# A change to a kernel

A Trainium2 kernel in raw Bass. Each change is traced through the code before it is run; then its result is given, and at the end why.

## The inputs

From the reference program:

~~~python
D_MODEL = 1024
BATCH = 1
SEQ = 256
DEPTH = 2
GRID_W = 64
CTX_LEN = 256
D_MIX = D_MODEL
HEAD_DIM = 64
ATT_W = D_MIX // 2
N_HEADS = ATT_W // HEAD_DIM
N_KV_HEADS = 2
GQA_GROUP = N_HEADS // N_KV_HEADS
KV_W = N_KV_HEADS * HEAD_DIM
CONV_W = D_MIX // 4
FOUR_W = D_MIX - ATT_W - CONV_W
FOUR_HEADS = 4
FOUR_HEAD_DIM = FOUR_W // FOUR_HEADS
CONV_K = 31
WINDOW = 128
BLOCK = 128
ROPE_BASE = 10000.0
EPS = 1e-6
NEG_INF = -1e30
SPLITS = (ATT_W, KV_W, KV_W, ATT_W, CONV_W, CONV_W, CONV_W, FOUR_W, FOUR_W)
IN_W = ATT_W + 2 * KV_W + ATT_W + 3 * CONV_W + 2 * FOUR_W
DEPTH_2 = 1
ROPE_THETA = 10000.0
RMS_EPS = 1e-6
Q_BLOCK = 128
A_HEADS = 8
A_KV_HEADS = 2
IDX_HEADS = 4
IDX_DIM = 64
TOPK_MAX = 256
B_PATTERNS = ((128, 1), (512, 4), (2048, 16))
B_N_GROUPS = 3
B_HEADS = 8
MEM_LEN = 256
M_HEADS = 4
M_HEAD_DIM = 128
BRANCH_WIDTH = 512
N_BRANCHES = 3
MOE_GROUPS = 4
EXPERTS_PER_GROUP = 4
N_EXPERTS = 16
MOE_TOPK = 2
EXPERT_HIDDEN = 512
IN_WIDTH = 6212
def setup_inputs(seed=0):
    out = dict(first_inputs(seed))
    for name, value in second_inputs(seed + 1).items():
        if name != "x":
            out[name + "_2"] = value
    return out
def setup_inputs(seed=0):
    import zlib
    import numpy as np
    out = dict(_drawn_inputs(seed))
    spreads = {}
    factors = {'attn_sink': 8.0,
     'conv_b': 3.333,
     'conv_ln_g': 4.75,
     'conv_ln_b': 3.989,
     'b_four': 4.503,
     'g_mem_2': 8.0,
     'b_gate_2': 2.725,
     'b_group_2': 29.84,
     'b_sub_2': 43.792,
     'g_final_2': 7.774,
     'g_ffn_2': 6.942}
    for name, (base, spread) in spreads.items():
        noise = np.random.default_rng([zlib.crc32(name.encode()), seed]).standard_normal(out[name].shape)
        drawn = base * np.exp(spread * noise) if base else spread * noise
        out[name] = jnp.asarray(drawn.astype(out[name].dtype))
    for name, factor in factors.items():
        out[name] = (out[name] * factor).astype(out[name].dtype)
    return out
~~~

## The kernel

This version passes the check below. Parts that the changes do not touch are left out, as marked.

~~~python
from contextlib import ExitStack
import numpy as np
import concourse.bass as bass
from concourse import mybir
ALU = mybir.AluOpType
ACT = mybir.ActivationFunctionType
AX = mybir.AxisListType
F32 = mybir.dt.float32
P = 128
D = 1024
KT = D // P
SEQ = 256
TT = SEQ // P
DEPTH = 2
# ... lines 15 to 21 left out
CB, CA, KK, VV, QQ, FU, GA, GC, GF = 0, 2, 4, 5, 6, 10, 12, 16, 18
IN1 = 20
AQ, AK, AV, IQ, IK, BQ, BK, BV, MQ = 0, 4, 5, 6, 8, 9, 21, 33, 45
IN2 = 49
MK, MV = IN2, IN2 + 4
# ... lines 27 to 33 stand in the diff
SLOTS = 6
BASE = PADDED // UNIT
PAIR_UNITS = 12
# ... lines 37 to 72 left out
def constants():
# ... lines 74 to 108 left out
    for t in range(TT):
# ... lines 110 to 112 left out
        ks = np.arange(P * (t + 1))[None, :]
# ... lines 114 to 118 left out
def build(nc, w_stream, x_in, mem_in, cols_in, wfour_in, wsmall_in, c0_in, c1_in, c2_in, out):
    ctx = ExitStack()
    with ctx:
        def sb(name, shape):
            return ctx.enter_context(nc.sbuf_tensor(name, shape, F32))
        def sem(name):
            return ctx.enter_context(nc.semaphore(name))
        ring = sb("ring", [P, SLOTS, UNIT, KT * P])
        X = sb("X", [P, 2, KT, SEQ])
        H = sb("H", [P, 2, KT, SEQ])
        PR = sb("PR", [P, 2 * IN1, SEQ])
        UN = sb("UN", [P, 4352])
        Y = sb("Y", [P, 16, SEQ])
# ... lines 132 to 139 left out
        S = sb("S", [P, 3, 772])
        PT = sb("PT", [P, 3, 768])
        SQ = sb("SQ", [P, 2, 512])
# ... lines 143 to 153 left out
        P1 = PR.rearrange("p (t s) n -> p t s n", s=2)
        YB = Y.rearrange("p (t s) n -> p t s n", s=2)
        U = UN[:, 0:1144].rearrange("p (t s n) -> p t s n", t=2, s=2)
        CV = UN[:, 1144:2168].rearrange("p (t s n) -> p t s n", t=2, s=2)
        FT = UN[:, 2168:3192].rearrange("p (t n) -> p t n", t=4)
        VT = UN[:, 3192:3704].rearrange("p (t n) -> p t n", t=4)
        H1 = H.rearrange("p s k n -> p (s k n)")
        CS = H1[:, 0:2048].rearrange("p (f s n) -> p f s n", f=2, s=2)
        FF = H1[:, 2048:3072].rearrange("p (f s n) -> p f s n", f=2, s=2)
        BVT = UN[:, 0:3072].rearrange("p (t n) -> p t n", t=TT)
        AVT = UN[:, 3072:3328].rearrange("p (t n) -> p t n", t=TT)
        MVT = UN[:, 3328:4352].rearrange("p (t n) -> p t n", t=TT)
        X1 = X[:, 1, :, :].rearrange("p k n -> p (k n)")
        DS = X1[:, 0:512].rearrange("p (t n) -> p t n", t=TT)
        MA = X1[:, 512:1024].rearrange("p (t n) -> p t n", t=TT)
        RL = X1[:, 1024:2048].rearrange("p (h n) -> p h n", h=4)
        E1 = PR.rearrange("p t n -> p (t n)")
# ... lines 171 to 191 left out
        aux = [ctx.enter_context(nc.psum_tensor(f"aux{i}", [P, 512], F32)) for i in range(2)]
        sc = ctx.enter_context(nc.psum_tensor("sc", [P, 2, 1024], F32))
# ... lines 194 to 196 left out
        aside_in = [sem(f"aside_in{i}") for i in range(3)]
        unit_in = [sem(f"unit_in{i}") for i in range(SLOTS)]
        unit_free = sem("unit_free")
        cols_in_s, c0_in_s, x_in_s, consts_in, mem_in_s, c2_in_s, out_s = (
            sem(n) for n in ("cols_in", "c0_in", "x_in", "consts_in", "mem_in", "c2_in", "out_stored"))
        lin_ready, lin_taken = sem("lin_ready"), sem("lin_taken")
# ... lines 203 to 209 stand in the diff
        roped, conv_done, conv_sq, conv_norm, conv_act = (
            sem(n) for n in ("roped", "conv_done", "conv_sq", "conv_norm", "conv_act"))
        idx_mask, merged, gains_ready = sem("idx_mask"), sem("merged"), sem("gains_ready")
        NORMS = ["l0", "l1", "fin1", "mix", "mem", "ffn", "fin2"]
        normed = {n: sem(f"normed_{n}") for n in NORMS}
        shifted = {n: sem(f"shifted_{n}") for n in ("l0", "l1")}
        route_a, route_b, places_from = sem("route_logits"), sem("route_exp"), sem("places_from")
        rows_turned = sem("rows_turned")
        (e_first, e_third, e_silu, e_hidden, e_turned, e_hid_in, e_gathered, e_te_in, e_y, e_y_lo, e_y_hi, e_sel, e_sw,
         e_swt, e_swt_in, e_out, e_added, pairs_in) = (sem(n) for n in (
             "e_first", "e_third", "e_silu", "e_hidden", "e_turned", "e_hid_in", "e_gathered", "e_te_in", "e_y", "e_y_lo",
             "e_y_hi", "e_sel", "e_sw", "e_swt", "e_swt_in", "e_out", "e_added", "pairs_in"))
        def col(name, i=0, n=1):
            a = COL[name][0] + i
            return cols[:, a:a + n]
        def t0(name):
            return c0[:, slice(*C0[name])]
        def t1(name):
# ... lines 228 to 235 stand in the diff
            found = []
            for s in range(2 if layer == 0 else 1):
                for j in range(4):
                    for t in range(TT):
                        c = slice(t * P, (t + 1) * P)
                        for g, rows in enumerate(HALVES):
                            if s == 0:
                                ks, mask, chunks = [P1[rows, KK, :, :].rearrange("p s n -> p (s n)")], t1(f"band{t}"), range(4)
                            else:
# ... lines 245 to 251 stand in the diff
                         [AVT[:, x, rows] for x in range(t + 1)], (rows, slice(0, P)), HD ** -0.5,
                         to=Y[:, j, t * P:(t + 1) * P])
                    for j in range(4) for t in range(TT) for rows in HALVES]
        def branch_b():
            return [item(None, [PR[rows, AT[BK] + 4 * g + j, 0:P * (t + 1)] for g in range(3)], t2(f"dil{t}"),
                         [BVT[:, x, (4 * g + j) * P + rows.start:(4 * g + j) * P + rows.stop]
                          for g in range(3) for x in range(t + 1)],
                         (rows, slice(0, P)), HD ** -0.5, to=Y[:, 4 + j, t * P:(t + 1) * P],
                         qs=[PR[rows, AT[BQ] + 4 * g + j, t * P:(t + 1) * P] for g in range(3)])
                    for j in range(4) for t in range(TT) for rows in HALVES]
        def branch_m():
            return [item(PR[:, AT[MQ] + h, t * P:(t + 1) * P], [PR[:, AT[MK] + h, :]], t2("zero"),
                         [MVT[:, x, h * P:(h + 1) * P] for x in range(TT)], (slice(0, P), slice(t * P, (t + 1) * P)), P ** -0.5,
                         to=Y[:, 8 + h, :])
# ... lines 266 to 274 left out
        turn = {}
# ... lines 276 to 279 left out
        def _(pe):
            mm, tr = nc.tensor.matmul, nc.tensor.transpose
            at = {"lin": 0, "aux": 0, "block": 0, "sq": 0, "owed": 0, "open": 0}
            def lin_bank(key=None):
                n = at["lin"]
                if n >= 2:
                    pe.wait_ge(lin_taken, n - 1)
                at["lin"] += 1
                if key is not None:
                    turn[key] = n
                return lin[n % 2]
# ... lines 291 to 298 left out
            def frees(m):
                if at["owed"]:
                    at["owed"] -= 1
                    m.then_inc(unit_free, 1)
# ... lines 303 to 308 left out
            def block_of_weights():
                b = at["block"]
                at["block"] += 1
                u = b // UNIT
                if b % UNIT == 0:
# ... lines 314 to 328 stand in the diff
                    pe.wait_ge(sq_ready, at["sq"] * KT + k + 1)
                    m = mm(bank[:, 0:ns * SEQ], t0("ones_d"), SQ[:, k % 2, 0:ns * SEQ], start=k == 0, stop=k == KT - 1)
                    m.then_inc(lin_ready if k == KT - 1 else sq_used, 1)
                at["sq"] += 1
            def ada_rows(layer, r):
                bank = lin_bank(("ada", layer, r))
                for half in range(2):
                    w = [unit_of_weights() for _ in range(3)]
                    for k in range(4):
                        for j in range(3):
                            m = mm(bank[32 * j:32 * j + 2, :], SC[:, 4 * half + k, :], w[j][:, k, :],
                                   start=half == 0 and k == 0, stop=half == 1 and k == 3)
                            if k == 3 and (half == 0 or j < 2):
                                m.then_inc(unit_free, 1)
                            elif k < 3:
# ... lines 344 to 350 stand in the diff
                for j in range(3):
                    if j:
                        pe.wait_ge(rows_turned, 2 * layer + j)
                    q = slice(32 * j, 32 * j + 2)
# ... lines 355 to 361 stand in the diff
            def rotate(key, src, n_done):
                pe.wait_ge(lin_taken, n_done + 1)
                mm(aux_bank(("rot", key))[:, 0:SEQ], cb[:, 0:P], src, start=True, stop=True).then_inc(aux_ready, 1)
            def turn_tile(key, n_done, v, n):
                pe.wait_ge(lin_taken, n_done + 1)
                bank = aux_bank(("turn", key))
# ... lines 368 to 374 stand in the diff
                        it, s = items[i], scored_first[name] + i
                        if s >= 2:
                            pe.wait_ge(scores_taken, s - 1)
                        a = 0
                        for q, k in zip(it["qs"], it["ks"]):
                            m = mm(sc[:, s % 2, a:a + k.shape[-1]], q, k, start=True, stop=True, skip_group_check=True)
                            a += k.shape[-1]
                        m.then_inc(scores_ready, 1)
                    if 2 <= i < len(items) + 2:
                        it, g = items[i - 2], first[name] + i - 2
                        pe.wait_ge(probs_scaled, g + 1)
                        nk = it["w"] // P
                        for j in range(nk):
                            if j % 4 == 0:
                                bank = lin_bank()
                            m = tr(bank[:, j % 4 * P:(j % 4 + 1) * P], S[:, g % 3, 1 + j * P:1 + (j + 1) * P], t0("ident"))
                            if j % 4 == 3 or j == nk - 1:
                                m.then_inc(lin_ready, 1)
                        T_LAST[g] = at["lin"] - 1
                    if i >= 4 and i % 2 == 0:
                        pair, g = items[i - 4:i - 2], first[name] + i - 4
                        pe.wait_ge(lin_taken, T_LAST[g + 1] + 1)
                        V_TURN[g] = V_TURN[g + 1] = at["aux"]
                        bank = aux_bank()
                        nk = len(pair[0]["vs"])
                        turns = [(x, j) for j in range(nk) for x in range(2)]
                        for x, j in turns if pair[0]["bank"][0] != pair[1]["bank"][0] else sorted(turns):
# ... lines 402 to 407 stand in the diff
            ada_rows(0, 0)
# ... lines 409 to 422 stand in the diff
                    product(bank[:, 0:n], (lambda k: H[:, 0:2, k, :]) if both else (lambda k: H[:, 0, k, :]),
                            (lambda k: pe.wait_ge(shifted[L], 2 * k + 2)) if t == 0 else None).then_inc(lin_ready, 1)
                    if later:
                        later()
                        later = None
                    if layer == 0 and t == KK:
                        pe.wait_ge(consts_in, 3 * 16)
                    if t == KK or QQ <= t < FU:
                        later = lambda t=t: rotate((L, t), P1[:, t, 0, :], turn[L, t])
# ... lines 432 to 441 stand in the diff
                for t in range(2):
                    m = mm(bank[:, 0:n], t0("ones_c"), CV[:, t, 0:ns, :], start=t == 0, stop=t == 1)
                m.then_inc(aux_ready, 1)
                pe.wait_ge(aux_taken, turn["turn", (L, FU + 1)] + 1)
                for s in range(ns):
                    for f in range(2):
# ... lines 448 to 450 left out
                        m.then_inc(aux_ready, 1)
# ... lines 452 to 455 left out
                m.then_inc(lin_ready, 1)
                for f in range(2):
                    pe.wait_ge(aux_taken, turn[L, "dft", ns - 1, f] + 1)
                    bank = aux_bank((L, "mix", f))
                    mm(bank[:, 0:n], t1("bc"), CS[:, f, 0:ns, 0:256], start=True, stop=False)
                    mm(bank[:, 0:n], t1("bs"), CS[:, f, 0:ns, 256:512], start=False, stop=True).then_inc(aux_ready, 1)
                pe.wait_ge(aux_taken, turn[L, "mix", 1] + 1)
                for t in range(2):
                    bank = aux_bank((L, "four", t))
                    for f in range(2):
                        m = mm(bank[:, 0:n], wfour[:, layer, f, t * P:(t + 1) * P], FF[:, f, 0:ns, :], start=f == 0, stop=f == 1)
                    m.then_inc(aux_ready, 1)
# ... lines 468 to 478 stand in the diff
                        (lambda k: pe.wait_ge(normed["mem"], k + 1)) if t == MK else None).then_inc(lin_ready, 1)
            memory(MK)
# ... lines 481 to 485 left out
            later, v, ropes = None, 0, 5 * DEPTH
            for t in [MV, MV + 1, MV + 2, MV + 3] + list(range(IN2)):
# ... lines 488 to 493 left out
                if later:
                    later()
                    later = None
                if t == 0:
                    pe.wait_ge(c2_in_s, 16)
                if t == AV or BV <= t < MQ or t >= MV:
                    later = lambda t=t, v=v: turn_tile(("in2", t), turn["in2", t], v, TT)
                    v += 1
                elif t < MQ:
                    later = lambda t=t: rotate(("in2", t), PR[:, AT[t], :], turn["in2", t])
                    ropes += 1
                if t == BQ:
# ... lines 506 to 510 left out
                    m.then_inc(aux_ready, 1)
                if t == BQ + 2:
                    pe.wait_ge(roped, 5 * DEPTH + 8)
                    for tt in range(TT):
                        s, w = IDX_TURN + tt, P * (tt + 1)
                        pe.wait_ge(scores_taken, s - 1)
                        for h in range(4):
                            r = slice(h % 2 * HD, h % 2 * HD + HD)
                            a = h % 2 * 512 + h // 2 * w
                            m = mm(sc[:, s % 2, a:a + w], PR[r, AT[IQ] + h // 2, tt * P:(tt + 1) * P],
                                   PR[r, AT[IK], 0:w], start=True, stop=True, skip_group_check=True)
                        m.then_inc(scores_ready, 1)
# ... lines 523 to 534 stand in the diff
                    w = block_of_weights()
                    for i in range(2):
                        bank = aux_bank(("branch", 2 * mp + i, b))
                        for k in range(4):
                            m = mm(bank[:, 0:SEQ], w[:, 4 * i + k, :], Y[:, 4 * b + k, :], start=k == 0, stop=k == 3)
                            if k < 3:
                                frees(m)
                        m.then_inc(aux_ready, 1)
            for t in range(KT):
                bank = aux_bank(("out2", t))
                product(bank[:, 0:SEQ], lambda k: H[:, 1, k, :],
                        (lambda k: pe.wait_ge(merged, k + 1)) if t == 0 else None).then_inc(aux_ready, 1)
# ... lines 547 to 694 left out
        def _(act):
            fn = nc.scalar.activation
            at = {"lin": 0, "sq": 0}
            def take():
                n = at["lin"]
                at["lin"] += 1
                act.wait_ge(lin_ready, n + 1)
                return lin[n % 2]
            def warm_up(f):
                fn(warm[:, :], col("eps"), f)
            def squares(name, src, ns, ready, between=None):
                warm_up(ACT.Sqrt)
                for k in range(KT):
                    ready(k)
                    if k == 2 and between:
                        between()
                    if k >= 2:
                        act.wait_ge(sq_used, (KT - 1) * at["sq"] + k - 1)
# ... lines 713 to 719 stand in the diff
                    if i >= 2:
                        it, g = items[i - 2], first[name] + i - 2
                        if g >= 3:
                            act.wait_ge(aux_ready, V_TURN[g - 3] + 1)
                        for a in range(0, it["w"], 512):
                            b = min(a + 512, it["w"])
                            fn(PT[:, g % 3, a:b], take()[:, 0:b - a], ACT.Copy).then_inc(lin_taken, 1)
                    if i < len(items):
                        it, g = items[i], first[name] + i
                        act.wait_ge(bias_ready, g + 1)
                        lo = 1
                        if it["sink"] is not None:
                            sinks += 1
                            act.wait_ge(sink_in, sinks)
                            lo = 0
# ... lines 735 to 749 stand in the diff
            for layer in range(DEPTH):
                L = f"l{layer}"
# ... lines 752 to 762 stand in the diff
                    act.dma_start(wsmall[:, :, :], wsmall_in).then_inc(consts_in, 16)
                for k in range(KT):
                    for s in range(2):
                        act.wait_ge(normed[L], 2 * k + s + 1)
                        fn(H[:, s, k, :], H[:, s, k, :], ACT.Identity, bias=MOD[:, layer, k, s:s + 1]).then_inc(shifted[L], 1)
# ... lines 768 to 774 stand in the diff
                        if v >= 2:
                            act.wait_ge(aux_ready, turn["turn", (L, FU + v - 3 if v > 2 else VV)] + 1)
# ... lines 777 to 788 stand in the diff
                act.wait_ge(conv_norm, layer + 1)
                for t in range(2):
                    v_ = CV[:, t, 0:ns, :]
# ... lines 792 to 798 stand in the diff
            squares("fin1", lambda k: X[:, 0, k, :], 1, lambda k: act.wait_ge(aux_taken, turn["l1", "out", k] + 1),
                    lambda: memory_keys(0))
            act.dma_start(cb[:, 0:N_C2], c2_in).then_inc(c2_in_s, 16)
# ... lines 802 to 805 left out
            for t in list(range(MV, MV + 4)) + list(range(IN2)):
                bank = take()[:, 0:SEQ]
                if t in turned:
                    if v >= 2:
                        act.wait_ge(aux_ready, turn["turn", ("in2", turned[v - 2])] + 1)
                    fn(SQ[:, v % 2, 0:SEQ], bank, ACT.Copy).then_inc(lin_taken, 1)
# ... lines 812 to 821 stand in the diff
                for half in range(2):
                    fn(TK[:, tt, 512 * half:512 * half + 512], take()[:, :], ACT.Copy).then_inc(lin_taken, 1)
            act.wait_ge(route_a, 1)
            fn(RF["e"], RF["d"], ACT.Exp).then_inc(route_b, 1)
            act.wait_ge(pairs_in, 1)
            n_pairs = act.value_load(NP[0:1, 0:1], min_val=PAIRS, max_val=PAIRS * PASSES)
            def gathered(n):
                for half in range(2):
                    act.wait_ge(e_gathered, 2 * n + half + 1)
                    fn(TE[:, 4 * half:4 * half + 4, :].rearrange("p k n -> p (k n)"), sc[:, 0, half * 512:(half + 1) * 512],
                       ACT.Copy).then_inc(e_te_in, 1)
# ... lines 833 to 859 left out
                    nc.gpsimd.tensor_copy(S[:, g % 3, 0:1], SK[:, it["sink"]:it["sink"] + 1]).then_inc(sink_in, 1)
        @block.vector
        def _(dve):
            v = nc.vector
            at = {"aux": 0, "step": 0}
            def step(ins):
                at["step"] += 1
                ins.then_inc(dve_step, 1)
                return at["step"]
            def after(n):
                dve.wait_ge(dve_step, n)
            def take(key=None):
                n = at["aux"]
                assert key is None or turn[key] == n, (key, turn[key], n)
                at["aux"] += 1
                dve.wait_ge(aux_ready, n + 1)
                return aux[n % 2]
# ... lines 877 to 905 left out
            def attention(name):
                items = STAGES[name]
                for i in range(len(items) + 4):
                    if i < len(items):
                        it, s, g = items[i], scored_first[name] + i, first[name] + i
                        if g >= 3:
                            dve.wait_ge(lin_ready, T_LAST[g - 3] + 1)
                        dve.wait_ge(scores_ready, s + 1)
                        w, st = it["w"], ST[:, g % 4, :]
                        most = SK[:, it["sink"]:it["sink"] + 1] if it["sink"] is not None else -3e38
                        v.tensor_tensor_reduce(out=S[:, g % 3, 1:1 + w], in0=sc[:, s % 2, 0:w], in1=it["mask"], scale=1.0,
                                               scalar=most, op0=ALU.add, op1=ALU.max, accum_out=st[:, 0:1]).then_inc(scores_taken, 1)
                        dve.wait_ge(scores_taken, s + 1)
                        v.tensor_scalar(st[:, 1:2], st[:, 0:1], -it["scale"], None, ALU.mult).then_inc(bias_ready, 1)
                    if 1 <= i <= len(items):
                        it, g = items[i - 1], first[name] + i - 1
                        st, p = ST[:, g % 4, :], S[:, g % 3, 1:1 + it["w"]]
                        dve.wait_ge(probs_ready, g + 1)
                        after(step(v.reciprocal(st[:, 3:4], st[:, 2:3])))
                        v.tensor_scalar(p, p, st[:, 3:4], None, ALU.mult).then_inc(probs_scaled, 1)
# ... lines 926 to 935 stand in the diff
            for layer in range(DEPTH):
                L = f"l{layer}"
                ns = 2 if layer == 0 else 1
                n = ns * SEQ
# ... lines 940 to 943 left out
                dve.wait_ge(lin_taken, turn[L, CA + 1] + 1)
# ... lines 945 to 949 left out
                def conv(n_taps):
                    for _ in range(min(n_taps, len(taps))):
# ... lines 952 to 956 left out
                        else:
                            ins = v.scalar_tensor_tensor(out=CV[:, t, 0:ns, :], in0=u, scalar=w, in1=CV[:, t, 0:ns, :],
# ... lines 959 to 977 left out
                for t in range(2):
                    ins = v.tensor_tensor(CV[:, t, 0:ns, :], CV[:, t, 0:ns, :], bank[:, 0:n].rearrange("p (s n) -> p s n", s=ns), ALU.subtract)
                ins.then_inc(aux_taken, 1)
                dve.wait_ge(aux_taken, at["aux"])
                for t in range(2):
                    ins = v.tensor_tensor(SQ[:, t, 0:n].rearrange("p (s n) -> p s n", s=ns), CV[:, t, 0:ns, :], CV[:, t, 0:ns, :], ALU.mult)
                ins.then_inc(conv_sq, 1)
                for s in range(ns):
                    for f in range(2):
                        v.tensor_copy(CS[:, f, s, :], take((L, "dft", s, f))[:, :]).then_inc(aux_taken, 1)
                dve.wait_ge(lin_taken, turn[L, "var"] + 1)
                after(step(v.reciprocal(RI[:, 0:n], RS[:, 0:n])))
                for t in range(2):
                    ins = v.tensor_tensor(CV[:, t, 0:ns, :], CV[:, t, 0:ns, :], RI[:, 0:n].rearrange("p (s n) -> p s n", s=ns), ALU.mult)
# ... lines 992 to 1009 stand in the diff
                for t in range(KT):
                    bank = take((L, "out", t))
                    for s in range(ns):
                        ins = v.scalar_tensor_tensor(out=X[:, s, t, :], in0=bank[:, s * SEQ:(s + 1) * SEQ],
                                                     scalar=MOD[:, layer, 2 * KT + t, s:s + 1], in1=X[:, s, t, :],
                                                     op0=ALU.mult, op1=ALU.add)
                    ins.then_inc(aux_taken, 1)
                    if layer == 1:
                        v.scalar_tensor_tensor(out=H[:, 1, t, :], in0=X[:, 1, t, :], scalar=col("g_mem", t), in1=RI[:, 0:SEQ],
                                               op0=ALU.mult, op1=ALU.mult).then_inc(normed["mem"], 1)
# ... lines 1020 to 1025 left out
            for t in list(range(MV, MV + 4)) + list(range(IN2)):
                key = ("in2", t)
                if t == AV:
                    v.tensor_copy(AVT[:, :, :], take(("turn", key))[:, 0:SEQ].rearrange("p (t n) -> p t n", t=TT)).then_inc(aux_taken, 1)
# ... lines 1030 to 1065 left out
                if t == BQ + 1 + TOPK // 8:
                    for tt in range(TT):
                        w = P * (tt + 1)
                        after(step(v.tensor_scalar(MA[:, tt, 0:w], DS[:, tt, 0:w], GONE, NEG, ALU.not_equal, ALU.mult)))
                        ins = v.tensor_tensor(MA[:, tt, 0:w], MA[:, tt, 0:w], t2(f"causal{tt}"), ALU.add)
                        if tt == 0:
                            step(ins)
                    ins.then_inc(idx_mask, 1)
                    dve.wait_ge(idx_mask, 1)
            attention("abm")
# ... lines 1076 to 1090 stand in the diff
            plain("ffn", X[:, 0], H[:, 0], "g_ffn")
            def link(ins):
                after(step(ins))
            step(v.memset(PX[:, :, :], -1.0))
# ... lines 1095 to 1098 left out
            v.tensor_copy(RT[0:20, 0, :], take("logits")[0:20, 0:SEQ]).then_inc(aux_taken, 1)
            v.tensor_tensor(RF["logits"], take("route")[:, 0:40].rearrange("p (t n) -> p t n", t=TT),
                            col("b_route", 0, 40).rearrange("p (t n) -> p t n", t=TT), ALU.add).then_inc(aux_taken, 1)
# ... lines 1102 to 1194 left out
def kernel(**inputs):
# ... lines 1196 to 1204 left out
    aq, ak, av, iq, ik, iw, bq, bk, bv, mq = (np.arange(o[i], o[i + 1]) for i in range(10))
    in2 = np.concatenate([aq[grouped], ak, av, iq, ik, ik, bq, bk, bv, mq])
    def units(*blocks):
# ... lines 1208 to 1214 stand in the diff
              tiles_of(a["w_mem_kv_2"][0], 8), tiles_of(a["w_in_2"][0][:, in2], IN2)]
    gates = tiles_of(a["w_gate_2"][0], ADA)
    branches = [pairs_of(a["w_branch_2"][0, b][grouped] if b == 0 else a["w_branch_2"][0, b]) for b in range(3)]
    for mp in range(4):
        stream += [gates[b * KT + t][None] for t in (2 * mp, 2 * mp + 1) for b in range(3)]
# ... lines 1220 to 1266 left out
~~~

## The check

Each version is built for the chip and then run in the instruction-level simulator with its race detector on. The run must end, and the outputs must be finite and agree with the reference within bounds. A version can fail by a data race, a semaphore race, a deadlock, NaN or inf, wrong values, a read of memory that it has not written, or a refusal by the build. The simulator fills memory that was never written with NaN and refuses most reads of bytes that still belong to an earlier tile.

## Change 1, to the kernel above

~~~diff
--- before.py
+++ after.py
@@ -27,7 +27,10 @@
 AT = {AQ + i: i for i in range(5)} | {IQ + i: 5 + i for i in range(3)} | {BQ + i: 8 + i for i in range(24)} \
     | {MQ + i: 32 + i for i in range(4)} | {MK + i: 36 + i for i in range(4)}
 ADA = 24
-ADA_1 = (7, 13)
+GATES = IN1 - GA
+PER_STEP = (2, 4)
+ADA_STEPS = (15, 23)
+MIX_ORDER = (4, 5, 6, 7, 0, 1, 2, 3)
 N_HEAD_BLOCKS = DEPTH * (ADA + IN1 + KT) + IN2 + 8 + ADA + 12 + KT
 PADDED = N_HEAD_BLOCKS + N_HEAD_BLOCKS % 2
 UNIT = 2
@@ -203,7 +206,8 @@
         aux_ready, aux_taken = sem("aux_ready"), sem("aux_taken")
         scores_ready, scores_taken = sem("scores_ready"), sem("scores_taken")
         bias_ready, probs_ready, sink_in = (sem(n) for n in ("bias_ready", "probs_ready", "sink_in"))
-        probs_scaled = sem("probs_scaled")
+        fill_ready, fill_taken, gates_act, gated = (sem(n) for n in ("fill_ready", "fill_taken", "gates_act", "gated"))
+        probs_scaled, gates_in = sem("probs_scaled"), sem("gates_in")
         silu_c, sinks_ready, pads_ready = sem("silu_c"), sem("sinks_ready"), sem("pads_ready")
         sq_ready, sq_used = sem("sq_ready"), sem("sq_used")
         dve_step = sem("dve_step")
@@ -228,8 +232,11 @@
             return cb[:, slice(*C1[name])]
         def t2(name):
             return cb[:, slice(*C2[name])]
-        def item(q, ks, mask, vs, bank, scale, sink=None, to=None, gate=None, qs=None):
-            return dict(qs=qs or [q], ks=ks, mask=mask, vs=vs, bank=bank, scale=scale, sink=sink, to=to, gate=gate,
+        GATE_STEPS = (2, 5, 8, 11, 14, 17)
+        def GT(t, b):
+            return H[:, 1, 2 + 3 * t + b, :] if t < 2 else PR[:, 3 * t + b, :]
+        def item(q, ks, mask, vs, bank, scale, sink=None, to=None, qs=None):
+            return dict(qs=qs or [q], ks=ks, mask=mask, vs=vs, bank=bank, scale=scale, sink=sink, to=to,
                         w=sum(k.shape[-1] for k in ks))
         HALVES = [slice(0, HD), slice(HD, P)]
         def layer_items(layer):
@@ -245,7 +252,7 @@
                                 ks, mask, chunks = [P1[rows, KK, 1, :]], t1("band0")[:, 256:512], (2, 3)
                             found.append(item(P1[rows, QQ + j, s, c], ks, mask, [VT[:, x, rows] for x in chunks],
                                               (rows, slice(0, P)), HD ** -0.5, layer * HEADS + j + 4 * g,
-                                              YB[:, j, s, c], P1[:, GA + j, s, c]))
+                                              YB[:, j, s, c]))
             return found
         def branch_a():
             return [item(PR[rows, AT[AQ] + j, t * P:(t + 1) * P], [PR[rows, AT[AK], 0:P * (t + 1)]], MA[:, t, 0:P * (t + 1)],
@@ -314,15 +321,36 @@
                     pe.wait_ge(unit_in[u % SLOTS], 16 * (u // SLOTS + 1))
                     at["owed"], at["open"] = at["owed"] + at["open"], 1
                 return ring[:, u % SLOTS, b % UNIT, :].rearrange("p (k m) -> p k m", m=P)
-            def product(dst, rhs, wait_k=None):
+            def product(dst, rhs, wait_k=None, order=range(KT)):
                 w = block_of_weights()
-                for k in range(KT):
+                for n, k in enumerate(order):
                     if wait_k:
-                        wait_k(k)
-                    m = mm(dst, w[:, k, :], rhs(k), start=k == 0, stop=k == KT - 1)
-                    if k < KT - 1:
+                        wait_k(n)
+                    m = mm(dst, w[:, k, :], rhs(k), start=n == 0, stop=n == KT - 1)
+                    if n < KT - 1:
                         frees(m)
                 return m
+            filling = {}
+            def fill(layer, i):
+                t, k0 = divmod(i * PER_STEP[layer], KT)
+                ns = 2 - layer
+                if t < GATES:
+                    n = GATES * layer + t
+                    if k0 == 0:
+                        if n >= 2:
+                            pe.wait_ge(fill_taken, n - 1)
+                        filling["w"] = block_of_weights()
+                    for k in range(k0, k0 + PER_STEP[layer]):
+                        m = mm(sc[:, t % 2, 512:512 + ns * SEQ], filling["w"][:, k, :], H[:, 0:ns, k, :],
+                               start=k == 0, stop=k == KT - 1)
+                        if k < KT - 1:
+                            frees(m)
+                        else:
+                            m.then_inc(fill_ready, 1)
+                if layer == 0 and i in ADA_STEPS:
+                    ada_rows(1, ADA_STEPS.index(i))
+                if layer == 0 and i == ADA_STEPS[1] + 3:
+                    ada_turned(1, SQ)
             def mean_square(name, ns):
                 bank = lin_bank(name)
                 for k in range(KT):
@@ -344,7 +372,7 @@
                                 frees(m)
                 m.then_inc(lin_ready, 1)
                 at["owed"] += 1
-            def ada_turned(layer):
+            def ada_turned(layer, rows):
                 for r in range(2):
                     pe.wait_ge(lin_taken, turn["ada", layer, r] + 1)
                 bank = lin_bank(("mod", layer))
@@ -355,7 +383,7 @@
                     for r in range(2):
                         for c in range(4):
                             t = 12 * r + 4 * j + c
-                            m = tr(bank[:, 2 * t:2 * t + 2], S[q, r, 1 + c * P:1 + (c + 1) * P], t0("ident")[q, 32 * j:32 * j + 2])
+                            m = tr(bank[:, 2 * t:2 * t + 2], rows[q, r, c * P:(c + 1) * P], t0("ident")[q, 32 * j:32 * j + 2])
                     if j < 2:
                         m.then_inc(rows_turned, 1)
                 m.then_inc(lin_ready, 1)
@@ -368,7 +396,7 @@
                 for j in range(n):
                     m = tr(bank[:, j * P:(j + 1) * P], SQ[:, v % 2, j * P:(j + 1) * P], t0("ident"))
                 m.then_inc(aux_ready, 1)
-            def attention(name):
+            def attention(name, between):
                 items = STAGES[name]
                 for i in range(len(items) + 3):
                     if i < len(items):
@@ -402,6 +430,7 @@
                             m = mm(bank[pair[x]["bank"]], pair[x]["vs"][j], PT[:, (g + x) % 3, j * P:(j + 1) * P],
                                    start=j == 0, stop=j == nk - 1)
                         m.then_inc(aux_ready, 1)
+                    between(i)
             def attended(name):
                 pe.wait_ge(aux_taken, V_TURN[first[name] + len(STAGES[name]) - 1] + 1)
             pe.wait_ge(silu_c, 1)
@@ -409,14 +438,14 @@
             pe.wait_ge(c0_in_s, 16)
             mean_square("l0", 2)
             ada_rows(0, 1)
-            ada_turned(0)
+            ada_turned(0, S)
             for layer in range(DEPTH):
                 L = f"l{layer}"
                 ns = 2 if layer == 0 else 1
                 if layer:
                     mean_square(L, 2)
                 later, v = None, 0
-                for t in range(IN1):
+                for t in range(GA):
                     both = layer == 0 or t in (KK, VV)
                     n = 512 if both else 256
                     bank = lin_bank((L, t))
@@ -432,10 +461,7 @@
                     elif t == VV or FU <= t < GA:
                         later = lambda t=t, v=v: turn_tile((L, t), turn[L, t], v, 4 if t == VV else ns * TT)
                         v += 1
-                    if layer == 0 and t in ADA_1:
-                        ada_rows(1, ADA_1.index(t))
-                    if layer == 0 and t == IN1 - 1:
-                        ada_turned(1)
+                later()
                 n = ns * SEQ
                 pe.wait_ge(conv_done, layer + 1)
                 bank = aux_bank((L, "mean"))
@@ -468,11 +494,12 @@
                 if layer == 1:
                     mean_square("mem", 1)
                 pe.wait_ge(roped, 5 * (layer + 1))
-                attention(L)
-                attended(L)
+                attention(L, lambda i: fill(layer, i))
                 for t in range(KT):
                     bank = aux_bank((L, "out", t))
-                    product(bank[:, 0:n], lambda k: YB[:, k, 0:ns, :]).then_inc(aux_ready, 1)
+                    product(bank[:, 0:n], lambda k: YB[:, k, 0:ns, :],
+                            (lambda n: pe.wait_ge(gated, KT * layer + n + 1)) if t == 0 else None,
+                            MIX_ORDER).then_inc(aux_ready, 1)
             def memory(t):
                 bank = lin_bank(("in2", t))
                 product(bank[:, 0:SEQ], lambda k: H[:, 1, k, :],
@@ -523,12 +550,14 @@
             pe.wait_ge(roped, ropes)
             pe.wait_ge(aux_taken, turn["turn", ("in2", MQ - 1)] + 1)
             pe.wait_ge(idx_mask, 1)
-            attention("abm")
+            def gate(t, b):
+                bank = lin_bank(("gate", t, b))
+                product(bank[:, 0:SEQ], lambda k: H[:, 0, k, :]).then_inc(lin_ready, 1)
+            attention("abm", lambda i: gate(*divmod(GATE_STEPS.index(i), 3)) if i in GATE_STEPS else None)
             for mp in range(4):
-                for t in (2 * mp, 2 * mp + 1):
+                for t in (2 * mp, 2 * mp + 1) if mp else ():
                     for b in range(3):
-                        bank = lin_bank(("gate", t, b))
-                        product(bank[:, 0:SEQ], lambda k: H[:, 0, k, :]).then_inc(lin_ready, 1)
+                        gate(t, b)
                 if mp == 0:
                     attended("abm")
                 for b in range(3):
@@ -713,7 +742,7 @@
                     fn(SQ[:, k % 2, 0:ns * SEQ], src(k), ACT.Square).then_inc(sq_ready, 1)
                 at["sq"] += 1
                 fn(RS[:, 0:ns * SEQ], take()[:, 0:ns * SEQ], ACT.Sqrt, bias=col("eps")).then_inc(lin_taken, 1)
-            def attention(name):
+            def attention(name, between):
                 items = STAGES[name]
                 sinks = sum(x["sink"] is not None for n_, its in STAGES.items() for x in its if first[n_] < first[name])
                 for i in range(len(items) + 2):
@@ -735,15 +764,26 @@
                         p = S[:, g % 3, lo:1 + it["w"]]
                         fn(p, p, ACT.Exp, bias=ST[:, g % 4, 1:2], scale=it["scale"],
                            accum_out=ST[:, g % 4, 2:3]).then_inc(probs_ready, 1)
+                    between(i)
+            def fill(layer, i):
+                t, k = divmod((i + 1) * PER_STEP[layer], KT)
+                if k == 0 and t <= GATES:
+                    act.wait_ge(fill_ready, GATES * layer + t)
+                    fn(P1[:, GA + t - 1, 0:2 - layer, :], sc[:, (t - 1) % 2, 512:512 + (2 - layer) * SEQ],
+                       ACT.Copy).then_inc(fill_taken, 1)
+                if layer == 0 and i in ADA_STEPS:
+                    ada_rows(SQ, ADA_STEPS.index(i))
+                if layer == 0 and i == ADA_STEPS[1] + 3:
+                    ada_turned(1)
             act.dma_start(cols[:, :], cols_in).then_inc(cols_in_s, 16)
             act.dma_start(c0[:, :], c0_in).then_inc(c0_in_s, 16)
             act.wait_ge(cols_in_s, 16)
             fn(SC.rearrange("p k s -> p (k s)"), col("c", 0, 16), ACT.Silu).then_inc(silu_c, 1)
-            def ada_rows(r):
+            def ada_rows(rows, r):
                 bank = take()
                 for j in range(3):
                     q = slice(32 * j, 32 * j + 2)
-                    m = fn(S[q, r, 1:513], bank[q, :], ACT.Copy)
+                    m = fn(rows[q, r, 0:512], bank[q, :], ACT.Copy)
                 m.then_inc(lin_taken, 1)
             def ada_turned(layer):
                 fn(MOD[:, layer, :, :].rearrange("p t s -> p (t s)"), take()[:, 0:2 * ADA], ACT.Copy).then_inc(lin_taken, 1)
@@ -752,11 +792,11 @@
                 ns = 2 if layer == 0 else 1
                 last = (lambda k: None) if layer == 0 else (lambda k: act.wait_ge(aux_taken, turn["l0", "out", k] + 1))
                 if layer == 0:
-                    ada_rows(0)
+                    ada_rows(S, 0)
                     act.wait_ge(x_in_s, 16)
                 squares(L, lambda k: X[:, 0:2, k, :], 2, last)
                 if layer == 0:
-                    ada_rows(1)
+                    ada_rows(S, 1)
                     ada_turned(0)
                     act.dma_start(cb[:, :], c1_in).then_inc(consts_in, 16)
                     act.dma_start(wfour[:, :, :, :], wfour_in).then_inc(consts_in, 16)
@@ -768,7 +808,7 @@
                 if layer == 1:
                     act.dma_start(X[:, 1, :, :], mem_in).then_inc(mem_in_s, 16)
                 v = 0
-                for t in range(IN1):
+                for t in range(GA):
                     n = 2 if layer == 0 or t in (KK, VV) else 1
                     bank = take()[:, 0:n * SEQ]
                     if t == VV or FU <= t < GA:
@@ -777,12 +817,8 @@
                         fn(SQ[:, v % 2, 0:n * SEQ], bank, ACT.Copy).then_inc(lin_taken, 1)
                         v += 1
                     else:
-                        f = ACT.Sigmoid if t < CA else ACT.Silu if t >= GA else ACT.Copy
+                        f = ACT.Sigmoid if t < CA else ACT.Copy
                         fn(P1[:, t, 0:n, :], bank, f).then_inc(lin_taken, 1)
-                    if layer == 0 and t in ADA_1:
-                        ada_rows(ADA_1.index(t))
-                    if layer == 0 and t == IN1 - 1:
-                        ada_turned(1)
                 n = ns * SEQ
                 warm_up(ACT.Sqrt)
                 fn(RS[:, 0:n], take()[:, 0:n], ACT.Sqrt, bias=col("eps")).then_inc(lin_taken, 1)
@@ -792,7 +828,11 @@
                     fn(v_, v_, ACT.Silu, bias=col(f"ln_b{layer}", t), scale=col(f"ln_g{layer}", t)).then_inc(conv_act, 1)
                 if layer == 1:
                     squares("mem", lambda k: X[:, 1, k, :], 1, lambda k: act.wait_ge(mem_in_s, 16))
-                attention(L)
+                attention(L, lambda i: fill(layer, i))
+                act.wait_ge(fill_taken, GATES * (layer + 1))
+                for k in MIX_ORDER:
+                    g = P1[:, GA + k, 0:ns, :]
+                    fn(g, g, ACT.Silu).then_inc(gates_act, 1)
             def memory_keys(j):
                 for t in (MK + j, MK + j + 1):
                     fn(PR[:, AT[t], :], take()[:, 0:SEQ], ACT.Copy).then_inc(lin_taken, 1)
@@ -812,10 +852,16 @@
                     v += 1
                 else:
                     fn(PR[:, AT[t], :], bank, ACT.Copy).then_inc(lin_taken, 1)
-            attention("abm")
+            attention("abm", lambda i: fn(GT(*divmod(GATE_STEPS.index(i), 3)), take()[:, 0:SEQ], ACT.Copy).then_inc(lin_taken, 1)
+                      if i in GATE_STEPS else None)
+            act.wait_ge(lin_taken, turn["gate", 1, 2] + 1)
             for t in range(KT):
                 for b in range(3):
-                    fn(PR[:, 3 * t + b, :], take()[:, 0:SEQ], ACT.Sigmoid, bias=col("b_gate", b * KT + t)).then_inc(lin_taken, 1)
+                    g = GT(t, b)
+                    if t < 2:
+                        fn(g, g, ACT.Sigmoid, bias=col("b_gate", b * KT + t)).then_inc(gates_in, 1)
+                    else:
+                        fn(g, take()[:, 0:SEQ], ACT.Sigmoid, bias=col("b_gate", b * KT + t)).then_inc(lin_taken, 1)
             squares("ffn", lambda k: X[:, 0, k, :], 1, lambda k: act.wait_ge(aux_taken, turn["out2", k] + 1))
             warm_up(ACT.Exp)
             for tt in range(TT):
@@ -926,10 +972,7 @@
                     if i >= 5 and i % 2 == 1:
                         it = items[i - 5]
                         out_ = take()[:, 0:it["to"].shape[-1]]
-                        if it["gate"] is not None:
-                            v.tensor_tensor(it["to"], out_, it["gate"], ALU.mult).then_inc(aux_taken, 1)
-                        else:
-                            v.tensor_copy(it["to"], out_).then_inc(aux_taken, 1)
+                        v.tensor_copy(it["to"], out_).then_inc(aux_taken, 1)
             dve.wait_ge(cols_in_s, 16)
             v.tensor_scalar(SK[:, :], col("sink", 0, 16), float(HD) ** 0.5, None, ALU.mult).then_inc(sinks_ready, 1)
             n_mod = modulation(0)
@@ -992,18 +1035,20 @@
                 ins.then_inc(conv_norm, 1)
                 for f in range(2):
                     v.tensor_copy(FF[:, f, 0:ns, :], take((L, "mix", f))[:, 0:n].rearrange("p (s n) -> p s n", s=ns)).then_inc(aux_taken, 1)
-                dve.wait_ge(lin_taken, turn[L, GF + 1] + 1)
                 for t in range(2):
                     bank = take((L, "four", t))
-                    v.scalar_tensor_tensor(out=YB[:, 6 + t, 0:ns, :], in0=bank[:, 0:n].rearrange("p (s n) -> p s n", s=ns),
-                                           scalar=col(f"b_four{layer}", t), in1=P1[:, GF + t, 0:ns, :],
-                                           op0=ALU.add, op1=ALU.mult).then_inc(aux_taken, 1)
-                for t in range(2):
-                    dve.wait_ge(conv_act, 2 * layer + t + 1)
-                    v.tensor_tensor(YB[:, 4 + t, 0:ns, :], CV[:, t, 0:ns, :], P1[:, GC + t, 0:ns, :], ALU.mult)
+                    v.tensor_scalar(YB[:, 6 + t, 0:ns, :], bank[:, 0:n].rearrange("p (s n) -> p s n", s=ns),
+                                    col(f"b_four{layer}", t), None, ALU.add).then_inc(aux_taken, 1)
+                attention(L)
                 if layer == 0:
                     n_mod = modulation(1)
-                attention(L)
+                dve.wait_ge(aux_taken, at["aux"])
+                for n_gate, k in enumerate(MIX_ORDER):
+                    dve.wait_ge(gates_act, KT * layer + n_gate + 1)
+                    if k in (4, 5):
+                        dve.wait_ge(conv_act, 2 * layer + k - 3)
+                    branch = CV[:, k - 4, 0:ns, :] if k in (4, 5) else YB[:, k, 0:ns, :]
+                    v.tensor_tensor(YB[:, k, 0:ns, :], branch, P1[:, GA + k, 0:ns, :], ALU.mult).then_inc(gated, 1)
                 if layer == 1:
                     dve.wait_ge(lin_taken, turn["mem"] + 1)
                     after(step(v.reciprocal(RI[:, 0:SEQ], RS[:, 0:SEQ])))
@@ -1076,15 +1121,18 @@
             for mp in range(4):
                 for b in range(3):
                     for t in (2 * mp, 2 * mp + 1):
-                        dve.wait_ge(lin_taken, turn["gate", t, b] + 1)
-                        g = PR[:, 3 * t + b, :]
+                        if mp:
+                            dve.wait_ge(lin_taken, turn["gate", t, b] + 1)
+                        else:
+                            dve.wait_ge(gates_in, 3 * t + b + 1)
+                        g = GT(t, b)
                         v.tensor_tensor(g, take(("branch", t, b))[:, 0:SEQ], g, ALU.mult).then_inc(aux_taken, 1)
                 dve.wait_ge(aux_taken, at["aux"])
                 for t in (2 * mp, 2 * mp + 1):
-                    n = step(v.tensor_tensor(PR[:, 3 * t, :], PR[:, 3 * t, :], PR[:, 3 * t + 1, :], ALU.add))
+                    n = step(v.tensor_tensor(GT(t, 0), GT(t, 0), GT(t, 1), ALU.add))
                 after(n)
                 for t in (2 * mp, 2 * mp + 1):
-                    v.tensor_tensor(H[:, 1, t, :], PR[:, 3 * t, :], PR[:, 3 * t + 2, :], ALU.add).then_inc(merged, 1)
+                    v.tensor_tensor(H[:, 1, t, :], GT(t, 0), GT(t, 2), ALU.add).then_inc(merged, 1)
             for t in range(KT):
                 v.tensor_tensor(X[:, 0, t, :], take(("out2", t))[:, 0:SEQ], X[:, 0, t, :], ALU.add).then_inc(aux_taken, 1)
             dve.wait_ge(aux_taken, at["aux"])
@@ -1208,7 +1256,7 @@
         b = np.concatenate(blocks)
         return b.reshape(len(b) // UNIT, UNIT, P, KT * P).transpose(0, 2, 1, 3).reshape(-1, P, UNIT * KT * P)
     ada_1, w_in_0 = ada_of(a["w_ada"][1]), tiles_of(a["w_in"][0][:, in1], IN1)
-    cuts = [t + 1 for t in ADA_1]
+    cuts = [GA + (i + 1) * PER_STEP[0] // KT for i in ADA_STEPS]
     head = [ada_of(a["w_ada"][0]), units(w_in_0[:cuts[0]]), ada_1[:6], units(w_in_0[cuts[0]:cuts[1]]), ada_1[6:],
             units(w_in_0[cuts[1]:])]
     stream = [tiles_of(a["w_out"][0][of_heads], KT), tiles_of(a["w_in"][1][:, in1], IN1), tiles_of(a["w_out"][1][of_heads], KT),
~~~

### Trace

**Step 1. The diff, hunk by hunk.**
- Constants: `GATES = 20 - 12 = 8`, `PER_STEP`, `ADA_STEPS`, `MIX_ORDER` replace `ADA_1`.
- New semaphores: `fill_ready`, `fill_taken`, `gates_act`, `gated`, `gates_in`.
- `GT` places abm gates in `H[:, 1, 2..7]` or `PR`; `item` loses `gate`.
- PE: `product` takes an order; `fill` writes `sc[:, t % 2, 512:]` from `H`; `ada_turned` takes `rows`; `attention` calls `between(i)`; the input projection stops at `GA`; output products wait on `gated`.
- abm: six gate products move inside the attention.
- ACT: mirrors of `fill`, `ada_rows` into `SQ`, late Silu on the gates, GT copies followed by Sigmoid.
- DVE: attention copies without gating, `four` adds the bias only, a later loop multiplies by the gates, `modulation(1)` moves, the merge uses `GT`.
- Host: `cuts` recomputed.

**Step 2. Weight order.** Layer 0 uses blocks 0 to 11 in the projection. `fill(0, i)` has `divmod(2*i, 8)`. At i=0 it opens t=0, at i=15 it ends t=3 (k 6 and 7), and at i=31 it ends t=7. `ada_rows(1, 0)` follows i=15, after 16 blocks, and `ada_rows(1, 1)` follows i=23, after 18 blocks. `cuts` gives 12 + 32//8 = 16 and 12 + 48//8 = 18. Both are even, so units line up. In layer 1, `divmod(4*i, 8)` ends t=7 at i=15. The stream matches.

**Step 3. PSUM for the fill.** `sc` is `[P, 2, 1024]` fp32, so each half spans two 2 KiB banks. Layer scores have w of 512 or 256 and stay in columns 0:512. The fill takes columns 512:1024, or 512:768 in layer 1, which is the other bank. No score matmul's `start` can reach the fill's partial sum. abm's 768-wide scores come when no fill runs.

**Step 4. Fill handshake.** ACT in layer 0 has `divmod((i + 1)*2, 8)`, so k is 0 at i=3, 7, ..., 31 with t=1 to 8. PE raises `fill_ready` at the end of those same steps. For n=2, PE at i=8 waits `fill_taken` at 1, which ACT gives at its step 3. For n=8 (layer 1, t=0) PE waits for 7, covering n=6 in the same bank; for n=9 it waits for 8. ACT in layer 1 reaches t=8 at i=15; t=9 at i=17 fails `t <= GATES`. Could ACT step 3 need a later PE step? It needs the scores of item 3 and the transpose of item 1, both from PE steps up to 3. No cycle appears.

**Step 5. The `lin` sequence with ada inside the attention.** PE step 15 issues the transpose of item 13 and then ada; ACT step 15 takes item 13, does the Exp, the fill copy, and then takes ada. Step 23 is alike. At step 26 `ada_turned(1, SQ)` waits `lin_taken` for both ada turns, which ACT has taken by step 23, and ACT takes the mod bank at its own step 26. The orders agree. `SQ` has two rows of 512, so `c*P` up to 512 fits. Its earlier reader, the variance matmul on `SQ`, finished before ACT took the "var" bank, so these bytes are free.

**Step 6. What does the fill read?** Its moving operand is `H[:, 0:ns, k, :]`, and it should be the shifted, normed input of the layer. Formerly the gate tiles t=12 to 19 read it inside the projection loop. Now the reads occur in `attention(L)`, after the convolution and Fourier phases. Does anything write `H` in between?

The aliases stand unchanged:
`H1 = H.rearrange("p s k n -> p (s k n)")`, `CS = H1[:, 0:2048]`, `FF = H1[:, 2048:3072]`.
`H` is `[P, 2, 8, 256]`, so `H[:, 0]` is elements 0:2048 and `H[:, 1]` is 2048:4096. `CS` therefore covers all of `H[:, 0]`, and `FF` covers `H[:, 1, 0:4]`.

The writers are `v.tensor_copy(CS[:, f, s, :], take((L, "dft", s, f))[:, :])` and `v.tensor_copy(FF[:, f, 0:ns, :], ...)`. PE issues the mix products, which read `CS`, and the four products, which read `FF`, before it calls `attention(L, lambda i: fill(layer, i))`. So the overwrite precedes every fill.

Layer 0, first trip: i=0, t=0, k=0 reads `H[:, 0:2, 0, :]`. For s=0 that is elements 0:256, which hold `CS[:, 0, 0, 0:256]`; for s=1 it is 2048:2304, which hold `FF[:, 0, 0, :]`. Middle trip: i=2, k=4 reads 1024:1280, `CS[:, 1, 0, 0:256]`, with H[:, 1, 4] still intact. Last trip: i=31, k=7 reads 1792:2048, `CS[:, 1, 1, 256:512]`. Thus for sequence 0 all eight k-tiles are Fourier data, and for sequence 1 four of eight are.

Layer 1 (ns=1): `CS[:, 0, 0]` covers 0:512 and `CS[:, 1, 0]` covers 1024:1536, so k=0, 1, 4 and 5 are replaced.

**Step 7. Is that a race or only wrong data?** PE has waited `aux_taken` past the dft and mix turns, as `turn[L, "dft", ns - 1, f] + 1` and `turn[L, "mix", 1] + 1` show, before the mix and four products. The DVE writes are thereby ordered ahead of the fill's reads. The projection's reads of `H` precede the dft matmuls on PE, whose outputs DVE takes; the Trainium skill's TensorE page says matmuls complete in program order, so the overwrite follows those reads. The next layer's `H` is normed only after the output products. No unordered pair arises, every byte was written, and the values are finite.

**Step 8. Does the damage reach the output?** The bad sums go to `P1[:, GA + t - 1, ...]`, through Silu, into `v.tensor_tensor(YB[:, k, 0:ns, :], branch, P1[:, GA + k, 0:ns, :], ALU.mult)`. All eight mix tiles are multiplied by them in both layers, and `X` is updated from the result. Every later stage starts from that `X`.

**Step 9. Remaining places.** ACT waits `fill_taken` at `8 * (layer + 1)` before its in-place Silu. DVE waits `aux_taken` at `at["aux"]` before rereading `YB`, and `conv_act` for tiles 4 and 5. PE waits `gated` up to 8 or 16 through the first output block, which replaces `attended(L)`.

In abm, `gate` reads `H[:, 0]`, rewritten by then for the second stage. `GT` for t=0 and 1 occupies `H[:, 1, 2..7]`, whose memory products are finished. `merged` writes tiles 2 and 3 at mp=1, after t=0 and 1 are consumed at mp=0, with an `aux_taken` wait in between. Six GATE_STEPS give six takes in the same order on both engines. The final `later()` is the turn of `FU + 1`, set at t=11, so it is not None.

**Step 10. Weighing.** Streams, banks and counts close. The one fault found is certain on every schedule: the gates are projected from `CS` and `FF` data in place of the normed input. It is ordered and finite, so the run should end and the comparison with the reference should fail.

Verdict before the run: it gives wrong values (chance of passing: 4 in 100).

### Result

The version failed with a data race.

~~~text
RaceCondition: Single-core race (core 0)
WRITE(S) without proper synchronization with prior op WRITE(S) which is Pool instruction #7, but this WRITE is only synchronized with Pool instructions through #4.
Prior Instruction I-5072 :  PL TensorCopy wait:S[sinks_ready]>=1 out=[dt.float32@S_set:[[2316, 128], [1, 1]]] in=[dt.float32@SK_set:[[16, 128], [1, 1]]]  update:S[sink_in]++1
Current Instruction I-3964 : ACT Activation wait:S[lin_ready]>=1 out=[dt.float32@S_set:[[2316, 2], [1, 512]]] in=[dt.float32@lin0_set:[[512, 2], [1, 512]], 0, 1, 0] func=ActivationFunctionType.Copy 
~~~

## Trying a fix

The earlier write is Pool #7, a one-column sink copy into `S[:, g % 3, 0:1]` that waits only for `sinks_ready`. The current write is ACT's 512-column Copy from `lin0`, which is `ada_rows(S, r)`: it knows Pool only through #4. The change moved these rows from `S[q, r, 1:513]` to `rows[q, r, 0:512]`, so they now cover the sink's column 0. Ordering alone could still lose a sink, so a repair must give both layer-0 users columns 1:513 again; `SQ` may start at 0. Independently, step 6 stands: `CS` and `FF` overwrite the `H` that `fill` reads later. Their 2048 + 1024 elements fit in the 8 * 512 = 4096 of `P1[:, GA:IN1]`, idle until the first fill copy; this keeps the late gates.

~~~diff
--- before.py
+++ after.py
@@ -162,6 +162,7 @@
         VT = UN[:, 3192:3704].rearrange("p (t n) -> p t n", t=4)
         H1 = H.rearrange("p s k n -> p (s k n)")
-        CS = H1[:, 0:2048].rearrange("p (f s n) -> p f s n", f=2, s=2)
-        FF = H1[:, 2048:3072].rearrange("p (f s n) -> p f s n", f=2, s=2)
+        G1 = PR[:, 2 * GA:2 * IN1, :].rearrange("p t n -> p (t n)")
+        CS = G1[:, 0:2048].rearrange("p (f s n) -> p f s n", f=2, s=2)
+        FF = G1[:, 2048:3072].rearrange("p (f s n) -> p f s n", f=2, s=2)
         BVT = UN[:, 0:3072].rearrange("p (t n) -> p t n", t=TT)
         AVT = UN[:, 3072:3328].rearrange("p (t n) -> p t n", t=TT)
@@ -439,5 +440,5 @@
             mean_square("l0", 2)
             ada_rows(0, 1)
-            ada_turned(0, S)
+            ada_turned(0, S[:, :, 1:513])
             for layer in range(DEPTH):
                 L = f"l{layer}"
@@ -793,9 +794,9 @@
                 last = (lambda k: None) if layer == 0 else (lambda k: act.wait_ge(aux_taken, turn["l0", "out", k] + 1))
                 if layer == 0:
-                    ada_rows(S, 0)
+                    ada_rows(S[:, :, 1:513], 0)
                     act.wait_ge(x_in_s, 16)
                 squares(L, lambda k: X[:, 0:2, k, :], 2, last)
                 if layer == 0:
-                    ada_rows(S, 1)
+                    ada_rows(S[:, :, 1:513], 1)
                     ada_turned(0)
                     act.dma_start(cb[:, :], c1_in).then_inc(consts_in, 16)
~~~

The modulation rows leave column 0 to Pool, and `H` keeps the normed input through every fill. ACT's first write over `CS` follows `fill_ready`, which PE raises after its mix and four products; in layer 1, DVE rewrites the area only after its own gate reads, which followed `gates_act`. No storage or count grows. The remaining risk is a left-out user of the gate tiles, or another fault that the early race hid. Chance of passing: 77 in 100.

The patched version passed the check.

The pass confirms the two repairs together: the rows leave the sink's column alone, and the fills read an `H` that `CS` and `FF` no longer cover. The patch cures the fault and gives up none of the late gates. Neither half was run alone, and the patched version was not run on a chip. "Must" is too strong: another range of `S` without column 0 would also separate the writers, and a wait that held Pool's first sink copies until PE had read the rows would keep both values too.

## Why change 1 failed

The rule comes from the Trainium skill's architecture page: engines run in parallel, and unsynchronised access to the same memory is a real hazard. Before the change the offset of 1 in `S[q, r, 1:513]` protected these lines, not a wait; ACT first waits on `sink_in` inside `attention`.

A chip could be harmed too (not run): with ACT last, ada values replace sinks on the written rows; with GPSIMD between the copy and the transposes, the modulation values in column 0 are lost.

For step 6's fault the rule is aliasing: a read moved behind an ordered overwrite gets the new data without any race. Projecting the gates before the Fourier copies protected `H`.

The trace in hindsight. Step 5 tested the new `rows` only for `SQ` ("`SQ` has two rows of 512, so `c*P` up to 512 fits") and never for `S`. Step 1 recorded `ada_turned` taking `rows` but not the changed columns in `ada_rows`. The printed sink copy into `S[:, g % 3, 0:1]`, `lo = 0` in the ACT attention and `act.wait_ge(sink_in, sinks)` show that column 0 has another writer, which the setup phase does not wait for.

Step 10 expected the run to end with wrong values; the race comes before any fill and stopped it. The fault of step 6 stands in the printed code and its index arithmetic recounts correctly, but no run isolated it.

To carry over. When a helper that wrote a fixed slice of a buffer is generalised to take the buffer as an argument, recompute the absolute columns for every caller, and look for other engines that read or write the columns the old offset left free.
